# A change to a kernel

A Trainium2 kernel in Tile. Each change is traced through the code before it is run; then its result is given, and at the end why.

## The inputs

From the reference program:

~~~python
D_MODEL = 1024
BATCH = 1
SEQ = 256
DEPTH = 1
CONV_WIDTH = 512
CONV_KERNEL = 31
N_HEADS = 8
QK_NOPE_DIM = 64
QK_ROPE_DIM = 32
V_HEAD_DIM = 64
Q_LORA_RANK = 384
KV_LORA_RANK = 256
ROPE_THETA = 10000.0
Q_BLOCK = 128
QK_HEAD_DIM = QK_NOPE_DIM + QK_ROPE_DIM
MLA_WIDTH = N_HEADS * V_HEAD_DIM
D_FF = 2816
FFN_KERNEL = 3
N_BRANCHES = 2
NORM_EPS = 1e-6
IN_SPLITS = (2 * CONV_WIDTH, Q_LORA_RANK, KV_LORA_RANK, QK_ROPE_DIM, N_BRANCHES * D_MODEL)
D_IN = 2 * CONV_WIDTH + Q_LORA_RANK + KV_LORA_RANK + QK_ROPE_DIM + N_BRANCHES * D_MODEL
DEPTH_2 = 2
CHUNK = 64
RMS_EPS = 1e-6
POOL_WINDOWS = (2, 4, 8, 16)
N_POOL_GROUPS = len(POOL_WINDOWS)
POOL_WIDTH = D_MODEL // 2
POOL_GROUP = POOL_WIDTH // N_POOL_GROUPS
CONV_CH = D_MODEL // 2
CONV_K = 3
MIX_IN0 = POOL_WIDTH + 3 * CONV_CH
HEAD_DIM = 64
N_Q_HEADS = D_MODEL // HEAD_DIM
N_KV_HEADS = 2
Q_PER_KV = N_Q_HEADS // N_KV_HEADS
WINDOW = 128
WINDOW_CHUNKS = -(-WINDOW // CHUNK)
N_BUCKETS = 32
MAX_DISTANCE = 128
def setup_inputs(seed=0):
    out = dict(first_inputs(seed))
    for name, value in second_inputs(seed + 1).items():
        if name != "x":
            out[name + "_2"] = value
    return out
def setup_inputs(seed=0):
    import zlib
    import numpy as np
    out = dict(_drawn_inputs(seed))
    spreads = {}
    factors = {'conv_ln_b': 2.702,
     'q_norm_g': 8.0,
     'kv_norm_g': 3.246,
     'ev_norm_ffn_2': 3.09,
     'od_norm_mix_2': 3.952,
     'od_sinks_2': 64.0,
     'od_b_o_2': 10.242,
     'od_norm_ffn_2': 2.67,
     'final_norm_2': 23.222,
     'od_b_qkv_2': 3.76}
    for name, (base, spread) in spreads.items():
        noise = np.random.default_rng([zlib.crc32(name.encode()), seed]).standard_normal(out[name].shape)
        drawn = base * np.exp(spread * noise) if base else spread * noise
        out[name] = __import__('jax').numpy.asarray(drawn.astype(out[name].dtype))
    for name, factor in factors.items():
        out[name] = (out[name] * factor).astype(out[name].dtype)
    return out
~~~

## The kernel

This version passes the check below. Parts that the changes do not touch are left out, as marked.

~~~python
import math
from collections import deque
from contextlib import ExitStack
import numpy as np
import concourse.bass as bass
import concourse.bacc as bacc
import concourse.tile as tile
from concourse import mybir
from concourse.bass_utils import run_bass_kernel_spmd
F32 = mybir.dt.float32
F32R = mybir.dt.float32r
I32 = mybir.dt.int32
AF = mybir.ActivationFunctionType
ALU = mybir.AluOpType
AX = mybir.AxisListType
PSUM = bass.MemoryType.PSUM
T = 256
D = 1024
KD = 8
FF = 2816
KF = 22
FE = 3584
NE = 8
H1 = 8
EPS = 1e-6
BAND = 384
TWO_PI = 6.283185307179586
# ... lines 28 to 30 left out
NCAP = 128
EARLY = 0
MANUAL = False
N_MORE = 5
LEAD0 = 8
LEAD1 = 13
N_HALF = 5
AHEAD = 3
NBG = 5
PG = 8
HASTE = 300
CONV_FIRST = 15
BRIEF = {"hl", "bias", "xqh", "xql", "K", "Q", "gate", "V", "P", "cy", "csq"}
PLAIN = {("conv_in", 0), ("conv_in", 1)} | {("gates", i) for i in range(PG)}
N_MM = 5
N_RAW = 6
N_PAIR = 26
def _tiles(w, cols, k0=0, kn=None):
    kt = w.shape[0] // 128
    kn = kt if kn is None else kn
    v = w.reshape(kt, 128, w.shape[1])[k0:k0 + kn][:, :, cols]
    return np.ascontiguousarray(v.transpose(1, 0, 2)).reshape(128, -1)
def _span(a, n):
    return np.arange(a, a + n)
def _perm_heads():
    return np.concatenate([np.concatenate([_span(64 * i, 64), _span(64 * (8 + i), 64)]) for i in range(8)])
def _dense_chunks():
    out = []
    def full(name, tag, k, starts, n=256):
        for s in starts:
            out.append((name, tag, _span(s, n), 0, k))
# ... lines 62 to 70 left out
    for half in range(2):
        cols = []
        for h in range(4 * half, 4 * half + 4):
            b = 96 * h
            cols += [_span(b, 96), _span(b + 80, 16), _span(b + 64, 16)]
        out.append(("w_uq", "uq", np.concatenate(cols), 0, 3))
    kn = np.concatenate([_span(128 * h, 64) for h in range(8)])
    vn = kn + 64
    out.append(("w_ukv", "ukv", np.concatenate([kn, vn]), 0, 2))
    full("w_in", "gates", 8, [1696 + 256 * i for i in range(EARLY, 8)])
    full("w_conv_out", "conv_out", 4, [0, 512], 512)
# ... lines 82 to 85 left out
    def down(name, tag):
        for c in range(4):
            for k0, kn in ((0, 8), (8, 8), (16, 6)):
                out.append((name, tag, _span(256 * c, 256), k0, kn))
    down("w_ffn_down", "down1")
    full("ev_w_in_2", "ev_in", 8, [0, 256, 1024, 1536, 1280, 1792, 512, 768])
# ... lines 92 to 95 left out
    down("ev_ffn_down_2", "down2")
    out.append(("od_w_qkv_2", "kv", _span(1024, 256), 0, 8))
    q = _perm_heads()
    for i in range(4):
        out.append(("od_w_qkv_2", "q", q[256 * i:256 * i + 256], 0, 8))
    full("od_w_o_2", "od_out", 8, [0, 256, 512, 768])
    return out
CHUNKS = _dense_chunks()
SIZES = [len(c[2]) * c[4] for c in CHUNKS]
STARTS = np.concatenate([[0], np.cumsum(SIZES)]).astype(np.int64) * 128
_VECS = [
# ... lines 107 to 109 left out
    ("ev_conv_w_2", 12), ("ev_norm_ffn_2", 8), ("od_norm_mix_2", 8), ("b_q", 8), ("b_kv", 2),
    ("od_b_o_2", 8), ("od_norm_ffn_2", 8), ("od_router_2", 64), ("trig", 3), ("count", 64),
]
POFF = {}
NP = 0
# ... lines 115 to 117 left out
def _vec(a):
    a = np.asarray(a)
    a = a.reshape(-1, a.shape[-1])
    r, c = a.shape
    return np.ascontiguousarray(a.reshape(r, c // 128, 128).transpose(2, 1, 0)).reshape(128, -1)
def _trig_columns():
    inv = (1.0 / (np.float32(10000.0) ** (np.arange(0, 32, 2, dtype=np.float32) / np.float32(32)))).astype(np.float32)
    p = np.arange(128)
    freq = inv[p % 16]
    turn = np.where(p < 96, 0.25, np.where(p < 112, 0.5, 0.0)).astype(np.float32)
    phase = (turn.astype(np.float64) * TWO_PI).astype(np.float32)
    return np.stack([freq, turn, phase], 1).astype(np.float32)
def _counts():
    t = np.arange(16, dtype=np.float32) + 1
    rows = [np.float32(1.0) / np.minimum(t, np.float32(w)) for w in (2, 4, 8, 16)]
    return np.broadcast_to(np.concatenate(rows).astype(np.float32), (128, 64))
def _buckets():
    nb, ex = 16, 8
    rel = np.arange(BAND) - 255
    n = np.abs(rel)
    nf = np.maximum(n, 1).astype(np.float32)
    large = ex + (np.log(nf / np.float32(ex)) / np.float32(math.log(128 / ex)) * np.float32(nb - ex)).astype(np.int32)
    large = np.minimum(large, nb - 1)
    b = np.where(rel > 0, nb, 0) + np.where(n < ex, n, large)
    return (np.arange(32)[:, None] == b[None, :]).astype(np.float32)
def _at(j, part):
    if part == 4:
        return 6 * j + 8 if j < 6 else 40
    return part + (6 * j - 2 if j else 0)
def _square_consts():
    i = np.eye(128, dtype=np.float32)
    u = np.triu(np.ones((128, 128), np.float32), 1)
    j = np.broadcast_to(np.arange(128, dtype=np.float32), (128, 128))
    return np.concatenate([i, u, j], 1)
def _layout(a):
# ... lines 153 to 156 left out
    wd = np.empty(int(STARTS[-1]), np.float32)
    for (name, _, cols, k0, kn), s, z in zip(CHUNKS, STARTS, SIZES):
        wd[s:s + 128 * z] = _tiles(g[name], cols, k0, kn).reshape(-1)
    o = np.ascontiguousarray(g["od_w_o_2"][_perm_heads()])
    for i, c in enumerate(CHUNKS):
        if c[1] == "od_out":
            wd[STARTS[i]:STARTS[i + 1]] = _tiles(o, c[2]).reshape(-1)
    we = np.empty((NE, 42, 128, 2048), np.float32)
    for n, base in (("od_exp_gate_2", 0), ("od_exp_up_2", 2)):
        w = g[n].reshape(NE, 2, 4, 128, 7, 512).transpose(0, 4, 1, 3, 2, 5).reshape(NE, 7, 2, 128, 2048)
        for j in range(7):
            we[:, _at(j, base):_at(j, base) + 2] = w[:, j]
    w = g["od_exp_down_2"].reshape(NE, 7, 2, 2, 128, 1024).transpose(0, 1, 2, 4, 3, 5).reshape(NE, 7, 2, 128, 2048)
    for j in range(7):
        we[:, _at(j, 4):_at(j, 4) + 2] = w[:, j]
    g["b_q"] = g["od_b_qkv_2"][:1024][_perm_heads()]
    g["b_kv"] = g["od_b_qkv_2"][1024:]
    g["trig"], g["count"] = _trig_columns(), _counts()
    g["od_router_2"] = np.ascontiguousarray(g["od_router_2"].T)
    pv = np.empty((128, NP), np.float32)
    for n, (s, c) in POFF.items():
        pv[:, s:s + c] = g[n] if n in ("trig", "count") else _vec(g[n])
    return {
        "x_t": np.ascontiguousarray(g["x"][0].reshape(T, 8, 128).transpose(2, 1, 0)).reshape(128, 2048),
# ... lines 181 to 184 left out
        "sinks": g["od_sinks_2"].reshape(1, 16),
        "final": g["final_norm_2"].reshape(1, D),
    }
class Stream:
    def __init__(self, k, srcs, plain):
        self.k, self.srcs, self.plain, self.wide, self.lead = k, srcs, plain, None, LEAD0
        self.loaded = self.split = self.used = 0
        self.halves = [(i, q) for i, (_, n) in enumerate(srcs) for q in range(1 if i in plain else -(-n // 1024))]
        self.raw, self.parts = {}, {}
    def load(self, upto):
        nc = self.k.nc
        while self.loaded < min(upto, len(self.srcs)):
            i = self.loaded
            ap, n = self.srcs[i]
            more = self.wide is not None and (i - self.wide) % (N_RAW + N_MORE) < N_MORE
            t = (self.k.more if more else self.k.raw).tile([128, 2048], F32, name="raw")
            nc.sync.dma_start(t[:, :n], ap)
            self.raw[i] = t
            self.loaded += 1
    def halve(self):
        nc = self.k.nc
        i, q = self.halves[self.split]
        self.split += 1
        self.load(i + 1)
        t, n = self.raw[i], self.srcs[i][1]
        if i in self.plain:
            self.parts[i] = [(t, None, n)]
            return
        n = min(1024, n - 1024 * q)
        hi = self.k.whi.tile([128, 1024], F32R, name="whi")
        lo = self.k.wlo.tile([128, 1024], F32R, name="wlo")
        v = t[:, 1024 * q:1024 * q + n]
        nc.scalar.activation(hi[:, :n], v, AF.Copy)
        nc.vector.tensor_sub(lo[:, :n], v, hi[:, :n].bitcast(F32))
        self.parts.setdefault(i, []).append((hi, lo, n))
    def next(self, kn):
        i = self.used
        self.load(i + self.lead)
        while self.split < len(self.halves) and (self.halves[self.split][0] <= i or self.ahead(i) < AHEAD):
            self.halve()
        self.used += 1
        cols = self.srcs[i][1] // kn
        out = []
        for hi, lo, n in self.parts.pop(i):
            out += [(hi[:, c:c + cols], lo if lo is None else lo[:, c:c + cols]) for c in range(0, n, cols)]
        return out
    def ahead(self, i):
        return sum(len(v) for j, v in self.parts.items() if j > i)
class Act:
    def __init__(self, tiles):
        self.p = tiles
    def __getitem__(self, i):
        return self.p[i // 2][:, i % 2]
class Body:
    def __init__(self, tc, ctx, aps, dbg=None, stop=None):
        self.tc, self.nc, self.ctx, self.a, self.dbg_aps, self.stop = tc, tc.nc, ctx, aps, dbg or {}, stop
        self.bg = deque()
    def dbg(self, name, act, n=128):
        if name in self.dbg_aps:
            for i, t in enumerate(act.p):
                t = t if t.dtype == F32 else t.bitcast(F32)
                self.nc.gpsimd.dma_start(self.dbg_aps[name][:n, 2 * i:2 * i + 2], t[:n])
    def par(self, name, i=0, n=1):
        s, _ = POFF[name]
        return self.vecs[:, s + i:s + i + n]
    def pair(self, name, dt=F32, shape=(128, 2, 256)):
        return (self.bp if name in BRIEF and self.bp else self.pp).tile(list(shape), dt, name=name, tag="pair")
    def act(self, name, n, dt=F32):
        return Act([self.pair(name, dt) for _ in range(n // 2)])
    def parts(self, name, n=8):
        return self.act(name + "h", n, F32R), self.act(name + "l", n, F32R)
    def row(self, name, shape=(128, 256), dt=F32):
        return self.rp.tile(list(shape), dt, name=name, tag="row")
    def small(self, name, n):
        return self.sm.tile([128, n], F32, name=name, tag=f"s{n}")
    def bank(self, shape=(128, 2, 256), name="mm", bufs=N_MM):
        return self.ps.tile(list(shape), F32, name=name, bufs=bufs)
    def aux(self, shape=(128, 2, 256)):
        return self.bank(shape, "aux", 8 - N_MM)
    def run_bg(self, n=1):
        for _ in range(n):
            while self.bg:
                g = self.bg[0]
                if next(g, "end") == "end":
                    self.bg.popleft()
                    continue
                self.bg.rotate(-1)
                break
    def drain_bg(self):
        while self.bg:
            self.run_bg()
    def mm(self, out, a, b, start, stop):
        self.nc.tensor.matmul(out, a, b, start=start, stop=stop, skip_group_check=True)
    def next(self, kn):
        self.w = self.st.next(kn)
    def mm3(self, ps, kn, nf, x, k0=0, first=True, last=True, c0=0):
        for k, (hi, lo) in enumerate(self.w):
            xh, xl = (None, None) if lo is None else (x[0][k0 + k], x[1][k0 + k])
            for f in range(nf):
                cs = slice(c0 + 128 * f, c0 + 128 * f + 128)
                if lo is None:
                    self.mm(ps[:, f], hi[:, cs], x[2][k0 + k], first and k == 0 and f == 0, last and k == kn - 1)
                    continue
                self.mm(ps[:, f], hi[:, cs], xh, first and k == 0 and f == 0, False)
                self.mm(ps[:, f], hi[:, cs], xl, False, False)
                self.mm(ps[:, f], lo[:, cs], xh, False, last and k == kn - 1)
    def dense(self, x, kn=8, c0=0, new=True, k0=0):
        if new:
            self.next(kn)
        ps = self.bank()
        self.mm3(ps, kn, 2, x, k0, c0=c0)
        return ps
    def halve(self, h, l, src, scale=None):
        nc = self.nc
        if scale is None:
            nc.scalar.activation(h, src, AF.Copy)
            nc.vector.tensor_sub(l, src, h.bitcast(F32))
        else:
            nc.scalar.activation(h, src, AF.Identity, scale=scale)
            nc.vector.scalar_tensor_tensor(l, src, scale, h.bitcast(F32), op0=ALU.mult, op1=ALU.subtract)
    def halve_scaled(self, dst, j, src, name):
        for f in range(2):
            self.halve(dst[0][2 * j + f], dst[1][2 * j + f], src[:, f], self.par(name, 2 * j + f))
    def stat(self):
        return {"acc": self.pair("acc"), "n": 0}
    def stat_add(self, s, v):
        nc = self.nc
        if s["n"] == 0:
            nc.scalar.activation(s["acc"], v, AF.Square)
        else:
            sq = self.pair("sq")
            nc.scalar.activation(sq, v, AF.Square)
            nc.vector.tensor_add(s["acc"], s["acc"], sq)
        s["n"] += 1
    def total(self, tiles):
        ps = self.aux()
        for i, t in enumerate(tiles):
            self.mm(ps[:, 0], self.ones, t, i == 0, i == len(tiles) - 1)
        return ps[:, 0]
    def inv_rms(self, name, ps, n):
        r = self.row(name)
        self.nc.scalar.activation(r, ps, AF.Sqrt, scale=1.0 / n, bias=self.eps)
        self.nc.vector.reciprocal(r, r)
        return r
    def stat_rms(self, name, s, n=D):
        return self.inv_rms(name, self.total([s["acc"][:, 0], s["acc"][:, 1]]), n)
    def both(self, t):
        return t[:, None, :].to_broadcast([128, 2, 256])
    def body(self):
        tc, nc, ctx, a = self.tc, self.nc, self.ctx, self.a
        self.n_raw = N_RAW
        pool = lambda n, b, **kw: ctx.enter_context(tc.tile_pool(name=n, bufs=b, **kw))
        self.cp = pool("cp", 1)
        self.raw, self.whi, self.wlo = pool("rawp", self.n_raw), pool("whip", N_HALF), pool("wlop", N_HALF)
        self.sm, self.rp, self.pp = pool("sm", 8), pool("rp", 8), pool("pp", N_PAIR)
        self.brief = ExitStack()
        self.bp = self.brief.enter_context(tc.tile_pool(name="bp", bufs=4 * N_MORE))
        self.ps = pool("psp", 1, space=PSUM)
        self.dram = pool("dramp", 1, space=bass.MemoryType.DRAM)
        if MANUAL:
            ctx.enter_context(tc.manual_schedule())
        else:
            ctx.enter_context(tc.manual_schedule(engines={mybir.EngineType.SP}))
        wd, we = a["w_dense"], a["w_exp"]
        srcs = [(bass.AP(tensor=wd.tensor, offset=wd.offset + int(s), ap=[[z, 128], [1, z]]), z)
                for s, z in zip(STARTS, SIZES)]
        srcs += [(we[e, i], 2048) for e in range(NE) for i in range(42)]
        plain = {i for i, c in enumerate(CHUNKS) if (c[1], sum(d[1] == c[1] for d in CHUNKS[:i])) in PLAIN}
        self.st = Stream(self, srcs, plain)
        self.x = self.act("x", 8)
        self.vecs = self.cp.tile([128, NP], F32, name="vecs")
        nc.scalar.dma_start(self.vecs, a["vecs"])
        for i in range(4):
            nc.sync.dma_start(self.x.p[i], a["x_t"][:, 512 * i:512 * i + 512].rearrange("p (k t) -> p k t", t=T))
        self.sq = self.cp.tile([128, 384], F32, name="squares")
        nc.gpsimd.dma_start(self.sq, a["squares"])
        self.ident, self.upper, self.iota = (self.sq[:, 128 * i:128 * i + 128] for i in range(3))
        self.ones = self.cp.tile([128, 128], F32, name="ones")
        nc.vector.memset(self.ones, 1.0)
        self.eps = self.cp.tile([128, 1], F32, name="eps")
        nc.vector.memset(self.eps, EPS)
        self.st.load(3)
        self.identr = self.cp.tile([128, 128], F32R, name="identr")
        self.first_norm()
        for f in (self.block1, self.ffn1, self.even, self.ffn2, self.odd, self.moe):
            f()
            if self.stop == f.__name__:
                return
    def first_norm(self):
# ... lines 374 to 376 left out
        for f in range(8):
            nc.scalar.activation(xg[f], self.x[f], AF.Identity, scale=self.par("norm1_g", f))
        for p in self.x.p:
            self.stat_add(s, p)
# ... lines 381 to 389 left out
    def trig(self):
# ... lines 391 to 395 left out
        nc.vector.tensor_copy(n, pi)
        nc.vector.tensor_scalar(ang, n, self.par("trig", 0), None, op0=ALU.mult)
        nc.vector.tensor_scalar(n, ang, 1.0 / TWO_PI, self.par("trig", 1), op0=ALU.mult, op1=ALU.add)
        nc.vector.tensor_scalar(n, n, 12582912.0, None, op0=ALU.add)
        nc.vector.tensor_scalar(n, n, -12582912.0, None, op0=ALU.add)
        for c in (C1, C2, C3):
            nc.vector.scalar_tensor_tensor(ang, n, -c, ang, op0=ALU.mult, op1=ALU.add)
        nc.vector.tensor_scalar(ang, ang, self.par("trig", 2), None, op0=ALU.add)
        nc.vector.tensor_scalar(ang, ang, -3.1415925, 3.1415925, op0=ALU.max, op1=ALU.min)
        nc.scalar.activation(ang, ang, AF.Sin)
    def block1(self):
        nc = self.nc
        u = self.cp.tile([128, 4, 286], F32, name="wide")
# ... lines 409 to 411 left out
        for i in range(2):
            x = self.xn if i else self.xg
            val, gate, z = self.dense(x), self.dense(x), self.pair("z")
            y = u[:, 2 * i:2 * i + 2, 15:271]
# ... lines 416 to 448 left out
        def gate():
            p = self.dense(self.xn)
            nc.scalar.activation(gates.p[self.gate_i], p, AF.Copy)
            self.gate_i += 1
            self.run_bg(NBG)
        for _ in range(EARLY):
            gate()
        cb = self.both(self.tg)
        for half in range(2):
# ... lines 458 to 472 left out
        V = []
# ... lines 474 to 488 left out
        for _ in range(CONV_FIRST):
# ... lines 490 to 492 left out
        for _ in range(EARLY, 8):
# ... lines 494 to 515 left out
    def project(self, y, gname, bias=None):
        s, xn = self.stat(), self.parts("xn")
        for j in range(4):
            self.residual(j, self.dense(y), s, xn, gname, bias)
        self.rstd, self.xn = self.stat_rms("rstd", s), xn
    def residual(self, j, ps, s, xn, gname, bias=None):
        nc = self.nc
        x = self.x.p[j]
        if bias is None:
            nc.vector.tensor_add(x, ps, x)
        else:
            for f in range(2):
                nc.vector.scalar_tensor_tensor(x[:, f], ps[:, f], self.par(bias, 2 * j + f), x[:, f],
                                               op0=ALU.add, op1=ALU.add)
        self.stat_add(s, x)
        if xn is not None:
            self.halve_scaled(xn, j, x, gname)
# ... lines 533 to 549 left out
        sq = self.act("csq", 4)
# ... lines 551 to 563 left out
    def mla(self, V, o):
        nc = self.nc
        scale = 96.0 ** -0.5
        P, PT = {}, {}
# ... lines 568 to 583 left out
        def turn(h):
            ps = self.aux()
            for k in range(2):
                for q in range(2):
                    nc.tensor.transpose(ps[:, k, 128 * q:128 * q + 128], P[h][:, q, 128 * k:128 * k + 128], self.ident)
            t = self.pair("PT")
            nc.scalar.activation(t, ps, AF.Copy)
            PT[h] = t
# ... lines 592 to 608 left out
    def ffn_mul(self, g, u):
        h, l = self.pair("hh", F32R), self.pair("hl", F32R)
        self.nc.vector.tensor_mul(g, g, u)
        self.halve(h, l, g)
        self.hid[0].p.append(h)
        self.hid[1].p.append(l)
    def down(self, done):
        for j in range(4):
            ps = self.bank()
            for k0, kn in ((0, 8), (8, 8), (16, 6)):
                self.next(kn)
                self.mm3(ps, kn, 2, self.hid, k0, k0 == 0, k0 == 16)
            done(j, ps)
# ... lines 622 to 645 left out
        def done(j, ps):
            self.residual(j, ps, s, None, None)
            for f in (2 * j, 2 * j + 1):
                nc.scalar.activation(x2[f], self.x[f], AF.Identity, scale=self.par("norm_f_g", f))
            self.halve_scaled(xn, j, x2.p[j], "ev_norm_mix_2")
            self.stat_add(s2, x2.p[j])
# ... lines 652 to 662 left out
    def even(self):
# ... lines 664 to 669 left out
        ping = [self.cp.tile([128, 272], F32, name=f"ping{i}") for i in range(2)]
# ... lines 671 to 686 left out
                nc.vector.tensor_mul(t[:, :16], d[:, 16:32], self.par("count", 16 * g, 16))
# ... lines 688 to 695 left out
        cs = []
# ... lines 697 to 734 left out
    def bias_table(self):
        nc = self.nc
        oh, rb = self.pair("buckets", shape=(32, BAND)), self.row("relb", (32, 16))
        nc.gpsimd.dma_start(oh, self.a["buckets"])
        nc.gpsimd.dma_start(rb, self.a["rel_bias"])
        ps = self.aux((128, BAND))
        self.mm(ps[:16], rb, oh, True, True)
        t = self.pair("band", shape=(16, BAND))
        nc.scalar.activation(t, ps[:16], AF.Copy)
        self.skew = self.dram.tile([16, 128 * BAND], F32, name="skew")
        nc.gpsimd.dma_start(self.skew.rearrange("h (q r) -> h q r", q=128),
                            t[:, None, :].to_broadcast([16, 128, BAND]))
    def bias_load(self):
        nc = self.nc
        self.bias = Act([self.pair("bias") for _ in range(8)])
        for i, t in enumerate(self.bias.p):
            src = bass.AP(tensor=self.skew.tensor, offset=self.skew.offset + 2 * i * 128 * BAND + 127,
                          ap=[[BAND - 1, 128], [128 * BAND, 2], [1, 256]])
            nc.gpsimd.dma_start(t, src)
            nc.gpsimd.memset(t[:64, :, 192:], -1e30)
            nc.gpsimd.memset(t[64:, :, :64], -1e30)
    def odd(self):
# ... lines 757 to 767 left out
        ps = self.aux((128, 2, 128))
        for b in range(2):
            nc.tensor.transpose(ps[:, b], kv[:, 1, 128 * b:128 * b + 128], self.ident)
        V = self.row("V2", (128, 2, 128))
# ... lines 772 to 775 left out
        live = []
        def step():
            for g in live[::-1]:
                if next(g, "end") == "end":
                    live.remove(g)
# ... lines 781 to 793 left out
        self.more = ctx.enter_context(self.tc.tile_pool(name="more", bufs=N_MORE, reuse_waits="tile"))
        self.st.wide, self.st.lead = self.st.loaded, LEAD1
        s = self.stat()
        self.x0 = [[self.pair("x0", shape=(128, 512)) for _ in range(2)] for _ in range(2)]
        self.xt = [[self.pair("xt", shape=(128, 512)) for _ in range(2)] for _ in range(2)]
        self.low = self.small("low", 8)
        nc.vector.tensor_scalar(self.low, self.iota[:, :NE], -8.0, None, op0=ALU.add)
        lg = self.aux((128, 2, 8))
        self.ex = {}
        for j in range(4):
            ps = self.dense(o)
            with self.tc.high_priority(offset=HASTE):
                x = self.x.p[j]
                for f in range(2):
                    nc.vector.scalar_tensor_tensor(x[:, f], ps[:, f], self.par("od_b_o_2", 2 * j + f), x[:, f],
                                                   op0=ALU.add, op1=ALU.add)
                for f in range(2):
                    for b in range(2):
# ... lines 812 to 816 left out
                if j == 3:
                    place = self.rank(lg)
                cs = slice(256 * (j % 2), 256 * (j % 2) + 256)
                for b in range(2):
                    nc.scalar.activation(self.x0[b][j // 2][:, cs], ps[:, b], AF.Copy)
                if j == 3:
                    place()
                    S = self.slots(0)
                    xe = self.feats(0, S)
# ... lines 826 to 830 left out
    def attend(self, i, kv, V, o):
        nc = self.nc
        s1, s0 = self.pair("s1"), self.row("s0", (128, 2, 128))
        for g in range(2):
            h, r = 8 * g + i, slice(64 * g, 64 * g + 64)
            ps = self.aux((128, BAND))
            self.mm(ps[:, :256], self.Q[i][r, 128:], kv[r, 0], True, True)
            self.mm(ps[:, 256:], self.Q[i][r, :128], kv[r, 0, :128], True, True)
            nc.vector.scalar_tensor_tensor(s1[:, g], ps[:, :256], 0.125, self.bias[h], op0=ALU.mult, op1=ALU.add)
            nc.vector.scalar_tensor_tensor(s0[:, g], ps[:, 256:], 0.125, self.bias[h][:, 128:], op0=ALU.mult, op1=ALU.add)
        m = self.small("m", 16)
        mx, nm, sm, se = (m[:, 4 * n:4 * n + 4].rearrange("p (b g) -> p b g", b=2) for n in range(4))
        sink = self.sinks[:, None, i::8].to_broadcast([128, 2, 2])
        nc.vector.tensor_reduce(mx[:, 0], s0, axis=AX.X, op=ALU.max)
        nc.vector.tensor_reduce(mx[:, 1], s1, axis=AX.X, op=ALU.max)
        nc.vector.tensor_tensor(mx, mx, sink, op=ALU.max)
        nc.vector.tensor_scalar(nm, mx, -1.0, None, op0=ALU.mult)
        nc.vector.tensor_tensor(se, sink, mx, op=ALU.subtract)
        for b, s in ((0, s0), (1, s1)):
            for g in range(2):
                nc.scalar.activation(s[:, g], s[:, g], AF.Exp, bias=nm[:, b, g:g + 1], accum_out=sm[:, b, g:g + 1])
        nc.scalar.activation(se, se, AF.Exp)
        nc.vector.tensor_add(sm, sm, se)
        nc.vector.reciprocal(sm, sm)
        for b, s in ((0, s0), (1, s1)):
            for g in range(2):
                nc.vector.tensor_scalar(s[:, g], s[:, g], sm[:, b, g:g + 1], None, op0=ALU.mult)
        yield
        pt = []
        for g in range(2):
            ps = self.aux((128, BAND))
            for n, t in enumerate((s0[:, g], s1[:, g, :128], s1[:, g, 128:])):
                nc.tensor.transpose(ps[:, 128 * n:128 * n + 128], t, self.ident)
            pt.append(self.pair("pt", shape=(128, BAND)))
            nc.scalar.activation(pt[g], ps, AF.Copy)
        yield
        ps = self.aux((128, 256))
        for g in range(2):
            r = slice(64 * g, 64 * g + 64)
            self.mm(ps[r], V[:, 0, r], pt[g][:, :256], True, False)
            self.mm(ps[r, 128:], V[:, 1, r], pt[g][:, 256:], False, True)
        self.halve(o[0][i], o[1][i], ps)
    def rank(self, lg):
        nc = self.nc
        sm = lambda n: self.cp.tile([128, 2, NE], F32, name=n)
        l, c, sel = sm("l"), sm("c"), sm("sel")
        oh1, oh2 = self.oh = sm("oh1"), sm("oh2")
        m = self.tops = self.cp.tile([128, 5, 2], F32, name="tops")
        up = lambda t: t[:, :, None].to_broadcast([128, 2, NE])
        io = self.iota[:, None, :NE].to_broadcast([128, 2, NE])
        low = self.low[:, None, :].to_broadcast([128, 2, NE])
        nc.vector.tensor_copy(l, lg)
        def top(oh, mx, at):
            nc.vector.tensor_reduce(mx, l, axis=AX.X, op=ALU.max)
            nc.vector.tensor_tensor(c, l, up(mx), op=ALU.is_equal)
            nc.vector.scalar_tensor_tensor(c, c, -8.0, io, op0=ALU.mult, op1=ALU.add)
            nc.vector.tensor_reduce(at, c, axis=AX.X, op=ALU.min)
            nc.vector.tensor_tensor(oh, low, up(at), op=ALU.is_equal)
        top(oh1, m[:, 0], m[:, 2])
        nc.vector.scalar_tensor_tensor(l, oh1, -3e38, l, op0=ALU.mult, op1=ALU.add)
        top(oh2, m[:, 1], m[:, 2])
        nc.vector.tensor_add(sel, oh1, oh2)
        pc = self.aux((128, 3, NE))
        self.mm(pc[:, 0], self.upper, sel[:, 0], True, True)
        self.mm(pc[:, 1], self.upper, sel[:, 1], True, False)
        self.mm(pc[:, 1], self.ones, sel[:, 0], False, True)
        self.place = sm("place")
        def place():
            nc.vector.scalar_tensor_tensor(self.place, pc[:, :2], 1.0, sel, op0=ALU.add, op1=ALU.mult)
            nc.vector.tensor_scalar(self.place, self.place, -1.0, None, op0=ALU.add)
            self.sel = sel
        return place
    def weigh(self, s):
        nc = self.nc
        oh1, oh2 = self.oh
        m = self.tops
        up = lambda t: t[:, :, None].to_broadcast([128, 2, NE])
        ps = self.aux((128, 2, 2))
        for b in range(2):
            for f in range(2):
                self.mm(ps[:, b], s["acc"][:, f, 128 * b:128 * b + 128], self.ones[:, :2], f == 0, f == 1)
        rs = self.small("rs", 2)
        nc.scalar.activation(rs, ps[:, :, 0], AF.Sqrt, scale=1.0 / D, bias=self.eps)
        nc.vector.reciprocal(rs, rs)
        w1, w2 = m[:, 3], m[:, 4]
        nc.vector.tensor_sub(m[:, 2], m[:, 1], m[:, 0])
        nc.vector.tensor_mul(m[:, 2], m[:, 2], rs)
        nc.scalar.activation(w2, m[:, 2], AF.Exp)
        nc.vector.tensor_scalar(w1, w2, 1.0, None, op0=ALU.add)
        nc.vector.reciprocal(w1, w1)
        nc.vector.tensor_mul(w2, w2, w1)
        self.scal = self.cp.tile([128, 2, NE, 2], F32, name="scal")
        nc.vector.tensor_copy(self.scal[:, :, :, 1], up(rs))
        nc.vector.tensor_mul(oh1, oh1, up(w1))
        nc.vector.tensor_mul(oh2, oh2, up(w2))
        nc.vector.tensor_add(self.scal[:, :, :, 0], oh1, oh2)
    def slots(self, e):
        S = self.row("S", (128, 2, NCAP))
        for b in range(2):
            self.nc.vector.tensor_scalar(S[:, b], self.iota, self.place[:, b, e:e + 1], None, op0=ALU.is_equal)
        return S
    def weights(self, e, S, xe):
        nc = self.nc
        S_t = self.row("St", (128, T), F32R)
        ps = self.aux((128, 258))
        for b in range(2):
            self.mm(ps[:, 256:], S[:, b], self.scal[:, b, e], b == 0, b == 1)
        for b in range(2):
            nc.tensor.transpose(ps[:, 128 * b:128 * b + 128], S[:, b], self.ident)
        cs = self.small("cs", 2)
        nc.vector.tensor_copy(cs, ps[:, 256:])
        nc.scalar.activation(S_t, ps[:, :256], AF.Copy)
        self.ex[e] = {"St": S_t, "cw": cs[:, 0:1], "rs": cs[:, 1:2], "x": xe}
    def feats(self, e, S):
        xe = [[self.pair("xe" + n, F32R, (128, 4, NCAP)) for _ in range(2)] for n in "hl"]
        for i in range(4):
            ps = self.aux((128, 2, NCAP))
            h, ks = i // 2, (2 * i % 4, 2 * i % 4 + 1)
            for k in ks:
                for b in range(2):
                    self.mm(ps[:, k % 2], self.x0[b][h][:, 128 * k:128 * k + 128], S[:, b], b == 0, b == 1)
            for k in ks:
                self.halve(xe[0][h][:, k], xe[1][h][:, k], ps[:, k % 2], self.par("od_norm_ffn_2", 4 * h + k))
        return xe
    def gather(self, e):
        S = self.slots(e)
        yield
        xe = self.feats(e, S)
        yield
        self.weights(e, S, xe)
    def wide_mm(self, ps, x):
        for h in range(2):
            self.next(4)
            for k, (hi, lo) in enumerate(self.w):
                xh, xl = x[0][h][:, k], x[1][h][:, k]
                self.mm(ps, xh, hi, h + k == 0, False)
                self.mm(ps, xl, hi, False, False)
                self.mm(ps, xh, lo, False, h + k == 4)
    def expert(self, e, before):
        nc = self.nc
        x = self.ex[e]
        out = [self.bank((128, 512)) for _ in range(2)]
        def turn(h):
            ps = self.aux((128, 4, NCAP))
            for k in range(4):
                nc.tensor.transpose(ps[:, k], h[:, 128 * k:128 * k + 128], self.ident)
            t = [self.pair("ht" + n, F32R, (128, 4, NCAP)) for n in "hl"]
            self.halve(t[0], t[1], ps)
            return t
        def down(j, t):
            for n in range(2):
                self.next(2)
                for c in range(2):
                    for k, (hi, lo) in enumerate(self.w):
                        f = 2 * n + k
                        hh, hl, cs = t[0][:, f], t[1][:, f], slice(512 * c, 512 * c + 512)
                        self.mm(out[c], hh, hi[:, cs], j + f == 0, False)
                        self.mm(out[c], hl, hi[:, cs], False, False)
                        self.mm(out[c], hh, lo[:, cs], False, j == 6 and f == 3)
        h = None
        for j in range(8):
            if j < 7:
                g = self.bank((128, 512))
                self.wide_mm(g, x["x"])
            if j == 0:
                before()
            if h is not None:
                t = turn(h)
            if j < 7:
                u = self.bank((128, 512))
                self.wide_mm(u, x["x"])
                h = self.pair("h", shape=(128, 512))
                nc.scalar.activation(h, g, AF.Silu, scale=x["rs"])
                nc.vector.scalar_tensor_tensor(h, u, x["rs"], h, op0=ALU.mult, op1=ALU.mult)
            if j:
                down(j - 1, t)
            self.run_bg()
        o = []
        for c in range(2):
            o.append([self.pair("o" + n, F32R, (128, 512)) for n in "hl"])
            self.halve(o[c][0], o[c][1], out[c], x["cw"])
        return x["St"], o, e == 0
    def scatter(self, S_t, o, first):
        for b in range(2):
            for c in range(2):
                ps = self.aux((128, 512))
                st = S_t[:, 128 * b:128 * b + 128]
                self.mm(ps, st, o[c][0], True, False)
                self.mm(ps, st, o[c][1], False, True)
                self.nc.vector.tensor_add(self.xt[b][c], ps, (self.x0 if first else self.xt)[b][c])
    def overflow(self):
        tc, nc = self.tc, self.nc
        pc = self.aux((128, NE))
        for b in range(2):
            self.mm(pc, self.ones, self.sel[:, b], b == 0, b == 1)
        most, top = self.small("most", 1), self.cp.tile([128, 1], I32, name="topi")
        nc.vector.tensor_reduce(most, pc, axis=AX.X, op=ALU.max)
        nc.vector.tensor_copy(top, most)
        late = self.cp.tile([128, 2, NE], F32, name="late")
        nc.vector.tensor_scalar(late, self.place, -float(NCAP), None, op0=ALU.add)
        n = nc.values_load(top[0:1, 0:1], min_val=0, max_val=T, skip_runtime_bounds_check_because="a count of tokens")
        with tc.If(n > NCAP):
            for e in range(NE):
                self.late_expert(e, late)
    def late_expert(self, e, late):
        nc = self.nc
        we = self.a["w_exp"]
        def chunk(i, k):
            t = self.raw.tile([128, 2048], F32, name="raw")
            nc.sync.dma_start(t, we[e, i])
            return t.rearrange("p (k c) -> p k c", k=k)
        S, S_t = self.row("S", (128, 2, NCAP)), self.row("St", (128, T))
        for b in range(2):
            nc.vector.tensor_scalar(S[:, b], self.iota, late[:, b, e:e + 1], None, op0=ALU.is_equal)
        ps = self.aux((128, 258))
        for b in range(2):
            nc.tensor.transpose(ps[:, 128 * b:128 * b + 128], S[:, b], self.ident)
        for b in range(2):
            self.mm(ps[:, 256:], S[:, b], self.scal[:, b, e], b == 0, b == 1)
        nc.scalar.activation(S_t, ps[:, :256], AF.Copy)
        cs = self.small("cs", 2)
        nc.vector.tensor_copy(cs, ps[:, 256:])
        xe = []
        for h in range(2):
            ps = self.aux((128, 4, NCAP))
            xe.append(self.pair("xe", shape=(128, 4, NCAP)))
            for k in range(4):
                for b in range(2):
                    self.mm(ps[:, k], self.x0[b][h][:, 128 * k:128 * k + 128], S[:, b], b == 0, b == 1)
                nc.scalar.activation(xe[h][:, k], ps[:, k], AF.Identity, scale=self.par("od_norm_ffn_2", 4 * h + k))
        ht = []
        for j in range(7):
            gu = []
            for part in range(2):
                ps = self.bank((128, 512))
                for h in range(2):
                    w = chunk(_at(j, 2 * part) + h, 4)
                    for k in range(4):
                        self.mm(ps, xe[h][:, k], w[:, k], h + k == 0, h + k == 4)
                gu.append(ps)
            t = self.pair("h", shape=(128, 512))
            nc.scalar.activation(t, gu[0], AF.Silu, scale=cs[:, 1:2])
            nc.vector.scalar_tensor_tensor(t, gu[1], cs[:, 1:2], t, op0=ALU.mult, op1=ALU.mult)
            ps = self.aux((128, 4, NCAP))
            for k in range(4):
                nc.tensor.transpose(ps[:, k], t[:, 128 * k:128 * k + 128], self.ident)
            ht.append(self.pair("ht", shape=(128, 4, NCAP)))
            nc.scalar.activation(ht[j], ps, AF.Copy)
        ps = [self.bank((128, 512)) for _ in range(2)]
        for f in range(28):
            if f % 2 == 0:
                w = chunk(_at(f // 4, 4) + f // 2 % 2, 2)
            for c in range(2):
                self.mm(ps[c], ht[f // 4][:, f % 4], w[:, f % 2, 512 * c:512 * c + 512], f == 0, f == 27)
        for c in range(2):
            o = self.pair("o", shape=(128, 512))
            nc.scalar.activation(o, ps[c], AF.Copy, scale=cs[:, 0:1])
            for b in range(2):
                py = self.aux((128, 512))
                self.mm(py, S_t[:, 128 * b:128 * b + 128], o, True, True)
                nc.vector.tensor_add(self.xt[b][c], py, self.xt[b][c])
    def moe(self):
        nc = self.nc
        last = None
        for e in range(NE):
            if e + 1 < NE:
                self.bg.append(self.gather(e + 1))
            last_out = last
            last = self.expert(e, lambda: last_out and self.scatter(*last_out))
            self.drain_bg()
        self.scatter(*last)
        self.overflow()
        fin = [self.pair("final", shape=(128, 512)) for _ in range(2)]
        for c in range(2):
            nc.gpsimd.dma_start(fin[c], self.a["final"][:, 512 * c:512 * c + 512].partition_broadcast(128)
                                .rearrange("p a t -> p (a t)"))
        ss = self.small("ss", 4)
        for b in range(2):
            for c in range(2):
                sq = self.pair("sq", shape=(128, 512))
                nc.scalar.activation(sq, self.xt[b][c], AF.Square, accum_out=ss[:, 2 * b + c:2 * b + c + 1])
        r = self.small("r", 2)
        v = ss.rearrange("p (b c) -> p b c", c=2)
        nc.vector.tensor_add(r, v[:, :, 0], v[:, :, 1])
        nc.scalar.activation(r, r, AF.Sqrt, scale=1.0 / D, bias=self.eps)
        nc.vector.reciprocal(r, r)
        for b in range(2):
            for c in range(2):
                y = self.pair("y", shape=(128, 512))
                nc.vector.scalar_tensor_tensor(y, self.xt[b][c], r[:, b:b + 1], fin[c], op0=ALU.mult, op1=ALU.mult)
                nc.sync.dma_start(self.a["out"][0, 128 * b:128 * b + 128, 512 * c:512 * c + 512], y)
def _program(tc, aps, dbg=None, stop=None):
    with ExitStack() as ctx:
        Body(tc, ctx, aps, dbg, stop).body()
def kernel(**inputs):
    arrays = _layout(inputs)
    nc = bacc.Bacc("TRN2", target_bir_lowering=False, num_devices=1)
    aps = {n: nc.dram_tensor(n, v.shape, mybir.dt.from_np(v.dtype), kind="ExternalInput").ap()
           for n, v in arrays.items()}
    aps["out"] = nc.dram_tensor("out", (1, T, D), F32, kind="ExternalOutput").ap()
    with tile.TileContext(nc) as tc:
        _program(tc, aps)
    r = run_bass_kernel_spmd(nc, [arrays], core_ids=[0])
    return r.results[0]["out"]
~~~

## The check

Each version is built for the chip and then run in the instruction-level simulator with its race detector on. The run must end, and the outputs must be finite and agree with the reference within bounds. A version can fail by a data race, a semaphore race, a deadlock, NaN or inf, wrong values, a read of memory that it has not written, or a refusal by the build. The simulator fills memory that was never written with NaN and refuses most reads of bytes that still belong to an earlier tile. Tile gives a tile its slot at its first write; tiles of one tag take their slots in the order in which the code first writes them, while other ready work may be reordered; a deadlock over slots is found when the kernel is built. The race detector takes semaphore waits and drains, with what follows from them, as order. Queue order serves between TensorE's matmuls and transposes, except in the row-tile case below; on another engine it does not order a compute instruction's write after an earlier compute instruction's read, whatever the distance. It also counts as data races, when nothing orders them, two engines on one PSUM bank and 32-partition quadrant, reads included; two matmuls from different row tiles of one tiling mode into one bank and quadrant; and two Pool instructions in which different Q7 cores both read or both write the same 16 partitions, the cores being counted from each operand's start partition. A wait on an engine's compute instruction covers its earlier compute instructions. Most reads of SBUF or PSUM bytes last written under another tensor's name are refused, padding included.

## Change 1, to the kernel above

~~~diff
--- before.py
+++ after.py
@@ -217,10 +217,10 @@
         nc.scalar.activation(hi[:, :n], v, AF.Copy)
         nc.vector.tensor_sub(lo[:, :n], v, hi[:, :n].bitcast(F32))
         self.parts.setdefault(i, []).append((hi, lo, n))
-    def next(self, kn):
+    def next(self, kn, held=0):
         i = self.used
         self.load(i + self.lead)
-        while self.split < len(self.halves) and (self.halves[self.split][0] <= i or self.ahead(i) < AHEAD):
+        while self.split < len(self.halves) and (self.halves[self.split][0] <= i or self.ahead(i) < min(AHEAD, N_HALF - 2 - held)):
             self.halve()
         self.used += 1
         cols = self.srcs[i][1] // kn
@@ -275,8 +275,8 @@
             self.run_bg()
     def mm(self, out, a, b, start, stop):
         self.nc.tensor.matmul(out, a, b, start=start, stop=stop, skip_group_check=True)
-    def next(self, kn):
-        self.w = self.st.next(kn)
+    def next(self, kn, held=0):
+        self.w = self.st.next(kn, held)
     def mm3(self, ps, kn, nf, x, k0=0, first=True, last=True, c0=0):
         for k, (hi, lo) in enumerate(self.w):
             xh, xl = (None, None) if lo is None else (x[0][k0 + k], x[1][k0 + k])
@@ -978,15 +978,23 @@
             self.halve(t[0], t[1], ps)
             return t
         def down(j, t):
+            ws = []
             for n in range(2):
-                self.next(2)
+                self.next(2, 2 * n if j == 6 else 0)
+                ws += self.w
+                if j < 6:
+                    for c in range(2):
+                        half(j, t, ws, c, (2 * n, 2 * n + 1))
+            if j == 6:
                 for c in range(2):
-                    for k, (hi, lo) in enumerate(self.w):
-                        f = 2 * n + k
-                        hh, hl, cs = t[0][:, f], t[1][:, f], slice(512 * c, 512 * c + 512)
-                        self.mm(out[c], hh, hi[:, cs], j + f == 0, False)
-                        self.mm(out[c], hl, hi[:, cs], False, False)
-                        self.mm(out[c], hh, lo[:, cs], False, j == 6 and f == 3)
+                    half(j, t, ws, c, range(4))
+        def half(j, t, ws, c, fs):
+            cs = slice(512 * c, 512 * c + 512)
+            for f in fs:
+                hh, hl, (hi, lo) = t[0][:, f], t[1][:, f], ws[f]
+                self.mm(out[c], hh, hi[:, cs], j + f == 0, False)
+                self.mm(out[c], hl, hi[:, cs], False, False)
+                self.mm(out[c], hh, lo[:, cs], False, j == 6 and f == 3)
         h = None
         for j in range(8):
             if j < 7:
@@ -1010,28 +1018,31 @@
             o.append([self.pair("o" + n, F32R, (128, 512)) for n in "hl"])
             self.halve(o[c][0], o[c][1], out[c], x["cw"])
         return x["St"], o, e == 0
-    def scatter(self, S_t, o, first):
-        for b in range(2):
-            for c in range(2):
+    def scatter(self, S_t, o, first, after=lambda b, c: None):
+        for c in range(2):
+            for b in range(2):
                 ps = self.aux((128, 512))
                 st = S_t[:, 128 * b:128 * b + 128]
                 self.mm(ps, st, o[c][0], True, False)
                 self.mm(ps, st, o[c][1], False, True)
                 self.nc.vector.tensor_add(self.xt[b][c], ps, (self.x0 if first else self.xt)[b][c])
-    def overflow(self):
-        tc, nc = self.tc, self.nc
+                after(b, c)
+    def count(self):
+        nc = self.nc
         pc = self.aux((128, NE))
         for b in range(2):
             self.mm(pc, self.ones, self.sel[:, b], b == 0, b == 1)
         most, top = self.small("most", 1), self.cp.tile([128, 1], I32, name="topi")
         nc.vector.tensor_reduce(most, pc, axis=AX.X, op=ALU.max)
         nc.vector.tensor_copy(top, most)
-        late = self.cp.tile([128, 2, NE], F32, name="late")
-        nc.vector.tensor_scalar(late, self.place, -float(NCAP), None, op0=ALU.add)
-        n = nc.values_load(top[0:1, 0:1], min_val=0, max_val=T, skip_runtime_bounds_check_because="a count of tokens")
-        with tc.If(n > NCAP):
+        self.late = self.cp.tile([128, 2, NE], F32, name="late")
+        nc.vector.tensor_scalar(self.late, self.place, -float(NCAP), None, op0=ALU.add)
+        self.most = nc.values_load(top[0:1, 0:1], min_val=0, max_val=T,
+                                   skip_runtime_bounds_check_because="a count of tokens")
+    def overflow(self):
+        with self.tc.If(self.most > NCAP):
             for e in range(NE):
-                self.late_expert(e, late)
+                self.late_expert(e, self.late)
     def late_expert(self, e, late):
         nc = self.nc
         we = self.a["w_exp"]
@@ -1058,7 +1069,7 @@
                 for b in range(2):
                     self.mm(ps[:, k], self.x0[b][h][:, 128 * k:128 * k + 128], S[:, b], b == 0, b == 1)
                 nc.scalar.activation(xe[h][:, k], ps[:, k], AF.Identity, scale=self.par("od_norm_ffn_2", 4 * h + k))
-        ht = []
+        out = [self.bank((128, 512)) for _ in range(2)]
         for j in range(7):
             gu = []
             for part in range(2):
@@ -1074,17 +1085,16 @@
             ps = self.aux((128, 4, NCAP))
             for k in range(4):
                 nc.tensor.transpose(ps[:, k], t[:, 128 * k:128 * k + 128], self.ident)
-            ht.append(self.pair("ht", shape=(128, 4, NCAP)))
-            nc.scalar.activation(ht[j], ps, AF.Copy)
-        ps = [self.bank((128, 512)) for _ in range(2)]
-        for f in range(28):
-            if f % 2 == 0:
-                w = chunk(_at(f // 4, 4) + f // 2 % 2, 2)
-            for c in range(2):
-                self.mm(ps[c], ht[f // 4][:, f % 4], w[:, f % 2, 512 * c:512 * c + 512], f == 0, f == 27)
+            ht = self.pair("ht", shape=(128, 4, NCAP))
+            nc.scalar.activation(ht, ps, AF.Copy)
+            for f in range(4):
+                if f % 2 == 0:
+                    w = chunk(_at(j, 4) + f // 2, 2)
+                for c in range(2):
+                    self.mm(out[c], ht[:, f], w[:, f % 2, 512 * c:512 * c + 512], j + f == 0, j + f == 9)
         for c in range(2):
             o = self.pair("o", shape=(128, 512))
-            nc.scalar.activation(o, ps[c], AF.Copy, scale=cs[:, 0:1])
+            nc.scalar.activation(o, out[c], AF.Copy, scale=cs[:, 0:1])
             for b in range(2):
                 py = self.aux((128, 512))
                 self.mm(py, S_t[:, 128 * b:128 * b + 128], o, True, True)
@@ -1095,20 +1105,25 @@
         for e in range(NE):
             if e + 1 < NE:
                 self.bg.append(self.gather(e + 1))
+            if e == 1:
+                self.count()
             last_out = last
             last = self.expert(e, lambda: last_out and self.scatter(*last_out))
             self.drain_bg()
-        self.scatter(*last)
-        self.overflow()
-        fin = [self.pair("final", shape=(128, 512)) for _ in range(2)]
+        fin = [self.cp.tile([128, 512], F32, name=f"final{c}") for c in range(2)]
         for c in range(2):
             nc.gpsimd.dma_start(fin[c], self.a["final"][:, 512 * c:512 * c + 512].partition_broadcast(128)
                                 .rearrange("p a t -> p (a t)"))
-        ss = self.small("ss", 4)
+        ss, y = self.small("ss", 4), {}
+        def after(b, c):
+            sq = self.pair("sq", shape=(128, 512))
+            nc.scalar.activation(sq, self.xt[b][c], AF.Square, accum_out=ss[:, 2 * b + c:2 * b + c + 1])
+            y[b, c] = self.pair("y", shape=(128, 512))
+            nc.vector.tensor_mul(y[b, c], self.xt[b][c], fin[c])
+        self.scatter(*last)
+        self.overflow()
         for b in range(2):
-            for c in range(2):
-                sq = self.pair("sq", shape=(128, 512))
-                nc.scalar.activation(sq, self.xt[b][c], AF.Square, accum_out=ss[:, 2 * b + c:2 * b + c + 1])
+            for c in range(2): after(b,c)
         r = self.small("r", 2)
         v = ss.rearrange("p (b c) -> p b c", c=2)
         nc.vector.tensor_add(r, v[:, :, 0], v[:, :, 1])
@@ -1116,9 +1131,13 @@
         nc.vector.reciprocal(r, r)
         for b in range(2):
             for c in range(2):
-                y = self.pair("y", shape=(128, 512))
-                nc.vector.scalar_tensor_tensor(y, self.xt[b][c], r[:, b:b + 1], fin[c], op0=ALU.mult, op1=ALU.mult)
-                nc.sync.dma_start(self.a["out"][0, 128 * b:128 * b + 128, 512 * c:512 * c + 512], y)
+                t = y[b, c]
+                if c:
+                    nc.scalar.activation(t, t, AF.Copy, scale=r[:, b:b + 1])
+                else:
+                    nc.vector.tensor_scalar(t, t, r[:, b:b + 1], None, op0=ALU.mult)
+                (nc.scalar if c else nc.sync).dma_start(
+                    self.a["out"][0, 128 * b:128 * b + 128, 512 * c:512 * c + 512], t)
 def _program(tc, aps, dbg=None, stop=None):
     with ExitStack() as ctx:
         Body(tc, ctx, aps, dbg, stop).body()
~~~

### Trace

1. Hunks in order.
- `Stream.next` and `Body.next` gain `held`, which caps the split-ahead at `min(AHEAD, N_HALF - 2 - held)`. This touches the `whi`/`wlo` slots (5 each).
- `down` gets a list `ws` and a helper `half`. For j == 6 the two chunks are held together and column half c = 0 is finished before c = 1. This touches the `out` banks.
- `scatter` swaps its loops and gains a no-op default `after`.
- `overflow` is divided. `count` does the matmul, `topi`, `late` and `values_load`; `overflow` keeps only the `If`.
- `late_expert` accumulates the down product inside the j loop in `out`, with a single `ht`.
- `moe` calls `count` at e == 1, moves `fin` from the `pair` tag into `cp`, forms `y` before `r`, scales on ACT for c = 1, and uses two DMA queues.

2. Cap with `held=0`: N_HALF - 2 - 0 = 3 = AHEAD, so every ordinary call is unchanged. For j == 6, n = 0, chunk i: the loop stops when `ahead(i)` is 3, so i+1 has two halves and i+2 has one. Live tiles are 2 + 3 = 5.

n = 1, chunk i+1, held = 2: the cap is min(3, 1) = 1. `ahead(i+1)` is 1 and `halves[split][0]` is i+2, which is not <= i+1, so no `halve` runs. Live: i has 2, i+1 has 2, i+2 has 1, total 5 of 5. Does anything need a sixth before the matmuls are written? The next `halve` is in the next expert's `next(4)`, which is written after both `half` calls. Those release four tiles without needing a new one. For the last expert the halves list simply runs out. This closes.

3. Indices in `half`. A 2048-column chunk with kn = 2 has `cols` = 1024, so `self.w` has two entries.
- First trip, j = 0, n = 0: ws has 2 entries and fs = (0, 1); start falls at j + f == 0 for each c.
- Middle trip, j = 3, n = 1: ws has 4 entries, fs = (2, 3), and neither flag is set.
- Last trip, j = 6: fs = 0..3 over four entries, and stop is at f = 3.

Per bank, the sequence of products is the same as before. Does c = 0 finishing first disturb c = 1? `out[0]` and `out[1]` are separate [128, 512] fp32 tiles of 2 KiB, one bank each; the Trainium skill's PSUM page limits the clearing by a first matmul to its own bank. `half` is defined after `down` but before the loop that calls it.

4. `late_expert`. `out` takes two of five "mm" slots, first written after the first `gu` pair. At most `out` (2), `gu` (2) and one following bank are live, and the second following bank waits for reads that need no later bank. Start is at j + f == 0, only (0, 0). Stop is at j + f == 9, only (6, 3). The chunk index was `_at(f//4, 4) + f//2 % 2` with global f = 4j + f'; (2j + f'//2) % 2 = f'//2, which equals the new expression. `w` is reloaded at f' = 0 and 2 and read as `w[:, f % 2]`. `ht` is written by the Copy before its eight reads. Up to seven live `pair` tiles become one or two. Transposes and products stay on PE, whose writes land in issue order. Same values.

5. `count` at e == 1. `self.sel` and `self.place` are written by `place()`, called in `odd` before `moe`. `pc` is a fresh "aux" bank, started at b == 0; its only reader is `tensor_reduce`, so the bank frees without help from expert 1. `top` and `late` are written once in `cp` and never rewritten, so the later `If` and `late_expert` read settled bytes.

6. Can the early `values_load` block SP? SP is manually ordered: `tc.manual_schedule(engines={mybir.EngineType.SP})`. With lead 13 and 5 + 6 = 11 raw slots, the last `next` of expert 0, for chunk i+1, asks for loads through i+13. Load i+13 takes the slot of chunk i+2, whose second half is split only in expert 1, written after `count`. So SP waits at load i+13 for ACT and DVE, and then comes to `values_load`.

Do ACT and DVE need SP's register load first? The split of i+2 reads a raw tile loaded earlier and needs a `whi` slot freed by expert 0's matmuls. The chain to `top` is PE, then DVE. Neither reads SP's register or a later load. ACT, DVE and PE are not manually ordered, so the printed dependencies have no cycle. Only if the builder bound `values_load` on all engines into one section in written order would one close; no printed line shows that. This remains a risk, not a finding.

7. `scatter` order. For each (b, c) the add reads and writes only its own `xt[b][c]` (or `x0` when first), so the swap changes the order and no value. The default `after` returns None. In `moe`, `self.scatter(*last)` passes no callback, then `self.overflow()`, then the loop calls `after(b,c)`. Does `y` miss the late additions? No: the square and the product are written after the `If`, with `late_expert`'s adds to `xt` before them.

8. `fin`: names `final0` and `final1` are distinct in the one-buffer pool, as `ping0` and `ping1` are. Each is filled by a gpsimd DMA before its `tensor_mul` reads it, under the same tile. The DMA's source shape is unchanged.

9. The tail. ACT's `accum_out` fills the four columns of `ss` before the add forms `r`. `y[b, c]` is written by DVE, then scaled in place: c = 1 on ACT with `AF.Copy, scale=r[:, b:b + 1]`, the operand form `late_expert` uses, and c = 0 on DVE. The DVE to ACT and ACT to DMA dependencies go through a tracked tile. `xt * fin * r` equals `xt * r * fin` up to rounding. The output DMAs write disjoint blocks; ACT can issue an HWDGE DMA and already does for `vecs`. Four `y`, four `xt` and a few `sq` are far below 26 `pair` slots.

10. Space. Per partition: raw 49152, whi and wlo 40960, pp 53248, bp or its successor `more` 40960, rp 8192: 192512 bytes. The printed `sm` tags add 1536 at 32-byte padding, giving 194048. Printed `cp` tiles: squares 1536, ones 512, eps 32, identr 512, wide 4576, pings 2176, routing tiles with late, tops, scal and topi about 672: 10016. Printed `vecs` columns 193 * 4 = 772. Sum 204836. The new `fin` adds 4096, giving 208932 against about 212992, so 4060 bytes remain. The left-out lines of `_VECS` and left-out `cp` tiles must fit there. A few hundred columns of vectors would take little over 1 KiB, but the total cannot be completed.

11. Weighing. No race, stale read or changed value was found. The riskiest new placement is `values_load` inside SP's weight stream, closed by the independence of `top` and of the split of chunk i+2 from SP's later work. After it comes the 4 KiB of `fin`. The forecast is a pass.

Verdict before the run: it passes the check (chance of passing: 74 in 100).

### Result

The version passed the check.

## Why change 1 passed

A near version deadlocked:

~~~text
DeadlockException: Deadlock detected!
Tile xe_17046 (needed by I-17032, BassTileConditionalBlock from kernel.py::1043) is waiting for a slot of tag 'pair' of pool 'pp' (bufs=26); only 10 of that tag's slots are held (by final_17011, final_17012, x0_7883, x0_7884, x0_7885, x0_7886, xt_7887, xt_7888, xt_7889, xt_7890), but this control-flow block can't start until as many are free as its body uses.
If the tiles on a line above must be live at the same time, raise bufs= for their tag or give some of them another tag.
  line 1150, in kernel: with tile.TileContext(nc) as tc:
~~~

From that version to this one:

~~~diff
--- before.py
+++ after.py
@@ -938,5 +938,5 @@
         for b in range(2):
             nc.tensor.transpose(ps[:, 128 * b:128 * b + 128], S[:, b], self.ident)
-        cs = self.small("cs", 8)[:, :2]
+        cs = self.small("cs", 2)
         nc.vector.tensor_copy(cs, ps[:, 256:])
         nc.scalar.activation(S_t, ps[:, :256], AF.Copy)
@@ -1060,5 +1060,5 @@
             self.mm(ps[:, 256:], S[:, b], self.scal[:, b, e], b == 0, b == 1)
         nc.scalar.activation(S_t, ps[:, :256], AF.Copy)
-        cs = self.small("cs", 8)[:, :2]
+        cs = self.small("cs", 2)
         nc.vector.tensor_copy(cs, ps[:, 256:])
         xe = []
@@ -1111,5 +1111,5 @@
             last = self.expert(e, lambda: last_out and self.scatter(*last_out))
             self.drain_bg()
-        fin = [self.pair("final", shape=(128, 512)) for _ in range(2)]
+        fin = [self.cp.tile([128, 512], F32, name=f"final{c}") for c in range(2)]
         for c in range(2):
             nc.gpsimd.dma_start(fin[c], self.a["final"][:, 512 * c:512 * c + 512].partition_broadcast(128)
~~~

The weakest place is `self.overflow()`, whose `If` body takes tiles of tag `pair` from `pp` (26 slots). The rule comes from the message: the block "can't start until as many are free as its body uses".

In this change `fin` is filled before the `If` and read after it in `nc.vector.tensor_mul(y[b, c], self.xt[b][c], fin[c])`, so it stays live across the block. In the near version it was `self.pair("final", shape=(128, 512))`. The message then lists 10 held slots: two `final`, four `x0`, four `xt`. That leaves 16, and the block could not start. The readers that would free `final` come only after the block, so the wait never ended.

The passing line `fin = [self.cp.tile([128, 512], F32, name=f"final{c}") for c in range(2)]` takes those two out of `pair`. The other eight remain, 18 are free, and the block starts. The need is therefore 17 or 18 free slots, though no message prints the figure. The kernel before the change filled `fin` after `self.overflow()`, so only the eight were held there.

`y` and `sq` are likewise first written after the block.

On a chip. No chip run of this version is shown, and a pass in the simulator leaves that open.

The trace in hindsight. The outcome was right, but the real risk was not closed: step 8 checks `fin` only for names and its DMA, and step 9's count, "far below 26 `pair` slots", is taken after the `If`. At the `If`, eight slots are held with `fin` in `cp` and ten with it in `pair`, and the body needs more than 16.

Step 10, "`vecs` columns 193 * 4 = 772", is false: the printed widths sum to 185, 740 bytes. The total is then 208900 and about 3,900 bytes remain, not 4060.

Step 6's doubt over `values_load` and step 10's over space are settled for the build and simulator by the pass; step 10 rested partly on left-out lines. Steps 2 to 5 and 7 hold when recounted.

To carry over. When a tile's first write moves ahead of a Tile `If` and its last read stays behind it, count the slots of its tag held at the block against what the body takes of that tag, not only what is live afterwards.
